# A change to a kernel

A Trainium2 kernel in Tile for eight cores. Each change is traced through the code before it is run; then its result is given, and at the end why.

## The inputs

From the reference program:

~~~python
D_MODEL = 1024
BATCH = 1
SEQ = 256
DEPTH = 2
N_MIXERS = 2
N_NSA_LAYERS = (DEPTH + 1) // 2
N_HG_LAYERS = DEPTH // 2
EPS = 1e-6
ROPE_THETA = 10000.0
NSA_HEADS = 16
NSA_KV_GROUPS = 4
NSA_HPG = NSA_HEADS // NSA_KV_GROUPS
NSA_HEAD_DIM = D_MODEL // NSA_HEADS
NSA_Q_W = NSA_HEADS * NSA_HEAD_DIM
NSA_KV_W = NSA_KV_GROUPS * NSA_HEAD_DIM
NSA_IN = 2 * NSA_Q_W + 6 * NSA_KV_W + 3 * NSA_HEADS
CMP_BLOCK = 32
CMP_STRIDE = 16
CMP_HIDDEN = 4 * NSA_HEAD_DIM
SEL_BLOCK = 64
SEL_TOPK = 16
WINDOW = 512
NSA_QBLOCK = 128
HG_EXPAND = 128
HG_HEADS = D_MODEL // HG_EXPAND
HG_KDIM = HG_EXPAND
HG_VDIM = D_MODEL // HG_HEADS
HG_K_W = HG_HEADS * HG_KDIM
HG_V_W = HG_HEADS * HG_VDIM
HG_IN = 2 * HG_K_W + 2 * HG_V_W
HG_CHUNK = 64
kernel_name = "nsa_hgrn2_interleaved_hybrid"
_drawn_inputs = setup_float32
def setup_float32(seed: int = 0) -> dict:
    key = jax.random.key(0)
    ks = jax.random.split(key, 16)
    nrm = lambda k, shape: jax.random.normal(k, shape, jnp.float32)
    w = lambda k, shape, fan_in: nrm(k, shape) * fan_in ** -0.5
    hd = NSA_HEAD_DIM
    return {
        "x": nrm(ks[0], (BATCH, SEQ, D_MODEL)),
        "norm_w": 1.0 + 0.01 * nrm(ks[1], (DEPTH, D_MODEL)),
        "nsa_w_in": w(ks[2], (N_NSA_LAYERS, D_MODEL, NSA_IN), D_MODEL),
        "nsa_pe_k": 0.02 * nrm(ks[3], (N_NSA_LAYERS, CMP_BLOCK, hd)),
        "nsa_pe_v": 0.02 * nrm(ks[4], (N_NSA_LAYERS, CMP_BLOCK, hd)),
        "nsa_wk1": w(ks[5], (N_NSA_LAYERS, CMP_BLOCK * hd, CMP_HIDDEN), CMP_BLOCK * hd),
        "nsa_wk2": w(ks[6], (N_NSA_LAYERS, CMP_HIDDEN, hd), CMP_HIDDEN),
        "nsa_wv1": w(ks[7], (N_NSA_LAYERS, CMP_BLOCK * hd, CMP_HIDDEN), CMP_BLOCK * hd),
        "nsa_wv2": w(ks[8], (N_NSA_LAYERS, CMP_HIDDEN, hd), CMP_HIDDEN),
        "nsa_w_out": w(ks[9], (N_NSA_LAYERS, NSA_Q_W, D_MODEL), NSA_Q_W),
        "hg_w_in": w(ks[10], (N_HG_LAYERS, D_MODEL, HG_IN), D_MODEL),
        "hg_lb_logits": 0.5 * nrm(ks[11], (DEPTH, HG_K_W)),
        "hg_norm": 1.0 + 0.01 * nrm(ks[12], (N_HG_LAYERS, HG_V_W)),
        "hg_w_out": w(ks[13], (N_HG_LAYERS, HG_V_W, D_MODEL), HG_V_W),
        "final_norm": 1.0 + 0.01 * nrm(ks[14], (D_MODEL,)),
    }
def setup_float32(seed=0):
    import zlib
    import numpy as np
    out = dict(_drawn_inputs(seed))
    spreads = {}
    factors = {'norm_w': 6.819,
     'nsa_pe_k': 8.0,
     'nsa_pe_v': 32.893,
     'hg_norm': 60.462,
     'final_norm': 33.144}
    for name, (base, spread) in spreads.items():
        noise = np.random.default_rng([zlib.crc32(name.encode()), seed]).standard_normal(out[name].shape)
        drawn = base * np.exp(spread * noise) if base else spread * noise
        out[name] = __import__('jax').numpy.asarray(drawn.astype(out[name].dtype))
    for name, factor in factors.items():
        out[name] = (out[name] * factor).astype(out[name].dtype)
    return out
def setup_inputs():
    return {k: jnp.asarray(v).astype(jnp.bfloat16) for k, v in setup_float32(0).items()}
~~~

## The kernel

This version passes the check below. Parts that the changes do not touch are left out, as marked.

~~~python
import numpy as np
import ml_dtypes
import concourse.bass as bass
from concourse import mybir
from concourse.masks import make_identity
from concourse.replica_groups import PhysicalAddress, get_dma_mask_from_physical, logical_to_physical_core_id
AF = mybir.ActivationFunctionType
ALU = mybir.AluOpType
AX = mybir.AxisListType
BF = mybir.dt.bfloat16
F32 = mybir.dt.float32
ET = mybir.EngineType
G8 = [list(range(8))]
NEG = -1.0e30
def input_shard_spec():
    return {}
def _consts():
    p = np.arange(128)
    c = {}
    ident = np.eye(128)
    causal = np.where(p[None, :] <= p[:, None], 0.0, NEG)
    pat = (p[:, None] % 32 == p[None, :] % 32) * 1.0
# ... lines 23 to 39 left out
    cc = np.tile(np.cos(angc), (4, 1)) * 0.125**0.5
    sc = np.concatenate([-np.sin(angc), np.sin(angc)] * 2, 0) * 0.125**0.5
    c["F"] = np.concatenate([rt.reshape(128, -1), cc, sc, (p[:, None] // 32 == np.arange(4)[None, :]) * 1.0], 1).astype(np.float32)
    sel = np.zeros((8, 128, 2, 32))
    for j in range(8):
# ... lines 45 to 48 left out
    c["S"] = sel.reshape(1024, 64).astype(ml_dtypes.bfloat16)
    sumsel = (p[:, None] % 16 == n[None, :]).astype(np.float32)
    vm = np.zeros((128, 2))
    for r in range(32):
        vm[r, r // 16] = 1.0
    M = np.zeros((2, 128, 8, 128))
    D = np.zeros((2, 128, 8, 128))
    for tau in range(2):
        for li in range(8):
            m = 128 >> li
            for a in range(128):
                g = 128 * tau + a
                blk = (g // (2 * m)) * 2 * m
                refi = blk + m - 1
                s = 128 * tau + p
                if g <= refi:
                    M[tau, :, li, a] = (s > g) & (s <= refi)
                    D[tau, a, li, a] = 1.0
                else:
                    M[tau, :, li, a] = (s > refi) & (s <= g)
    assert np.array_equal(M[0, :, 1:], M[1, :, 1:]) and np.array_equal(D[0, :, 1:], D[1, :, 1:])
    fm = np.zeros((128, 5, 32))
    for i, m in enumerate((8, 4, 2, 1)):
        s = p[:, None] % 32
        q = np.arange(32)[None, :]
        fm[:, i] = (s // (2 * m) == q // (2 * m)) & ((s // m) % 2 == 0) & ((q // m) % 2 == 1)
    fm[:, 4] = p[:, None] % 32 == np.arange(32)[None, :]
    bm = np.zeros((128, 4, 32))
    for j in range(4):
        bm[32 * j : 32 * j + 32, j] = 1.0
    c["H"] = np.concatenate([M[0].reshape(128, 1024), M[1][:, 0], fm.reshape(128, 160), bm.reshape(128, 128)], 1).astype(
        ml_dtypes.bfloat16
    )
    assert np.array_equal(D[0], ident[:, None, :] * (1 - M[0]))
    c["B"] = np.concatenate([sumsel, vm], 1).astype(ml_dtypes.bfloat16)
    return c
def kernel(tc, ins, outs):
    with tc.manual_schedule(engines={ET.PE, ET.SP, ET.Activation, ET.DVE}):
        _body(tc, ins, outs)
def _body(tc, ins, outs):
    nc = tc.nc
    C = _consts()
    dA = nc.inline_tensor(C["A"], name="cst_a")
    dF = nc.inline_tensor(C["F"], name="cst_f")
    dS = nc.inline_tensor(C["S"], name="cst_s")
    dH = nc.inline_tensor(C["H"], name="cst_h")
    dB = nc.inline_tensor(C["B"], name="cst_b")
    NF = C["F"].shape[1]
    NH = C["H"].shape[1]
    x = ins["x"]
    W = ins["nsa_w_in"]
    WH = ins["hg_w_in"]
    out = outs[0]
    sy = nc.sync
    act = nc.scalar
    dve = nc.vector
    pool = nc.gpsimd
    pe = nc.tensor
    pid = nc.sync.partition_id()
    grp = pid // 2
    with tc.sbuf_pool(name="sb", bufs=1) as sb, tc.tile_pool(name="ps", bufs=1, space=bass.MemoryType.PSUM) as ps:
        def T(name, shape, dt=BF):
            return sb.tile(list(shape), dt, name=name, tag=name)
        def P(bank, name, shape, dt=F32):
            return ps.tile(list(shape), dt, name=name, tag="bank" + bank)
        xn = T("xn", [128, 2, 1024])
        act.dma_start(out=xn[:, 0, :], in_=x[0, 0:128, :])
        cA = T("cA", [128, 448])
        vec = T("vec", [16, 128])
        act.dma_start(out=vec[:], in_=ins["norm_w"][:, :].rearrange("l (k p) -> (l k) p", p=128))
        ident = T("ident", [128, 128])
        make_identity(nc, ident[:])
        ident = ident[:]
        causal = cA[:, 128:256]
        act.dma_start(out=xn[:, 1, :], in_=x[0, 128:256, :])
        act.preload_act_table_set("natural_log_exp_and_others")
        Wk = W[0].rearrange("(k p) c -> p k c", p=128)
        wqk = T("wqk", [128, 8, 4, 64])
        selt = T("selt", [128, 2, 32])
        for kh in range(2):
            ks_ = slice(4 * kh, 4 * kh + 4)
            sy.dma_start(
                out=wqk[:, ks_, 0:2, :].rearrange("p k a c -> p k (a c)"), in_=Wk[:, ks_, bass.ds(pid * 128, 128)]
            )
            for b in range(2):
                sy.dma_start(out=wqk[:, ks_, 2 + b, :], in_=Wk[:, ks_, bass.ds(grp * 64 + 1536 + 512 * b, 64)])
            if kh == 0:
                sy.dma_start(out=selt[:].rearrange("p a b -> p (a b)"), in_=dS[bass.ds(pid * 128, 128), :])
        cF = T("cF", [128, NF], F32)
        rope = cF[:, 0:256].rearrange("p (t a d) -> p t a d", t=2, a=2)
        csc = cF[:, 256:288].rearrange("p (i n) -> p i n", i=2)
        rmask = cF[:, 288:292]
        wkc = T("wkc", [128, 8, 512])
        sy.dma_start(out=wkc[:, 0:4, :], in_=Wk[:, 0:4, 1024:1536])
        sy.dma_start(out=cF[:], in_=dF[:, :])
        sy.dma_start(out=wkc[:, 4:8, :], in_=Wk[:, 4:8, 1024:1536])
        pev = T("pev", [4, 128])
        for i, nm_ in enumerate(("nsa_pe_k", "nsa_pe_v")):
            sy.dma_start(
                out=pev[2 * i : 2 * i + 2, :],
                in_=ins[nm_][0].rearrange("c d -> (c d)").rearrange("(a r) -> a r", a=2)[:, bass.ds(pid * 128, 128)],
            )
        sy.dma_start(out=cA[:, 128:448], in_=dA[:, 128:448])
        cB = T("cB", [128, 18])
        sy.dma_start(out=cB[:], in_=dB[:, :])
        sumsel = cB[:, 0:16]
        w1 = T("w1", [128, 2, 2, 256])
        for kv, nm_ in enumerate(("nsa_wk1", "nsa_wv1")):
            sy.dma_start(
                out=w1[:, kv, :, :],
                in_=ins[nm_][0].rearrange("(a r) f -> r a f", a=2)[bass.ds(pid * 128, 128), :, :],
            )
        wvz = T("wvz", [128, 8, 262])
        sy.dma_start(out=wvz[:, :, 134:262], in_=Wk[:, :, bass.ds(pid * 128 + 2608, 128)])
        sy.dma_start(out=wvz[:, :, 128:134], in_=Wk[:, :, bass.ds(pid * 6 + 2560, 6)])
        w2 = T("w2", [128, 2, 2, 64])
        for kv, nm_ in enumerate(("nsa_wk2", "nsa_wv2")):
            sy.dma_start(out=w2[:, kv, :, :], in_=ins[nm_][0].rearrange("(a p) f -> p a f", p=128))
        for b in range(2):
            sy.dma_start(out=wvz[:, :, 64 * b : 64 * b + 64], in_=Wk[:, :, bass.ds(grp * 64 + 1792 + 512 * b, 64)])
        wo = T("wo", [128, 8, 1024])
        wov = ins["nsa_w_out"][0].rearrange("(k p) c -> p k c", p=128)
        def load_wo(k):
            return sy.dma_start(out=wo[:, k : k + 2, :], in_=wov[:, k : k + 2, :])
        xs = T("xs", [128, 256])
        for j in range(4):
            sy.dma_start(out=xs[32 * j : 32 * j + 32, :], in_=x[0, bass.ds(pid * 32, 32), 256 * j : 256 * j + 256])
        gated1 = load_wo(0)
        load_wo(2)
        lbl = T("lbl", [128, 2, 128])
        gnb = T("gnb", [128, 128])
        fnb = T("fnb", [128, 256])
        for l in range(2):
            sy.dma_start(out=lbl[:, l, :], in_=ins["hg_lb_logits"][l : l + 1, bass.ds(pid * 128, 128)].to_broadcast([128, 128]))
        lbc = T("lbc", [128, 2])
        for l in range(2):
            sy.dma_start(out=lbc[:, l : l + 1], in_=ins["hg_lb_logits"][l, bass.ds(pid * 128, 128)].unsqueeze(1))
        load_wo(4)
        load_wo(6)
        whg = T("whg", [128, 4, 8, 128])
        WHv = WH[0].rearrange("(k p) c -> p k c", p=128)
        def load_whg(i, off, k0=0, k1=8):
            return sy.dma_start(out=whg[:, i, k0:k1, :], in_=WHv[:, k0:k1, bass.ds(pid * 128 + off, 128)])
        cH = T("cH", [128, NH])
        Mx = cH[:, 0:1024].rearrange("p (l a) -> p l a", l=8)
        M1 = cH[:, 1024:1152]
        fmask = cH[:, 1152:1312].rearrange("p (l a) -> p l a", l=5)
        bmask = cH[:, 1312:1440].rearrange("p (j a) -> p j a", j=4)
        load_whg(0, 1024)
        gated2 = load_whg(1, 0)
        load_whg(3, 2048, 0, 4)
        gated3 = load_whg(3, 2048, 4, 8)
        sy.dma_start(out=cH[:], in_=dH[:, :])
        load_whg(2, 3072)
        sy.dma_start(out=gnb[:], in_=ins["hg_norm"][0:1, bass.ds(pid * 128, 128)].to_broadcast([128, 128]))
        wh = T("wh", [128, 8, 1024])
        whv = ins["hg_w_out"][0].rearrange("(k p) c -> p k c", p=128)
        gated4 = None
        for k in range(0, 8, 2):
            ld = sy.dma_start(out=wh[:, k : k + 2, :], in_=whv[:, k : k + 2, :])
            gated4 = gated4 or ld
        for j in range(4):
            sy.dma_start(
                out=fnb[32 * j : 32 * j + 32, :],
                in_=ins["final_norm"][256 * j : 256 * j + 256].unsqueeze(0).to_broadcast([32, 256]),
            )
        def gate(dma, inst):
            tc.add_manual_dep(
                dma.ins if hasattr(dma, "ins") else dma,
                (inst.ins if hasattr(inst, "ins") else inst).name,
                mybir.DependencyInfo(mybir.DependencyClass.Sync, mybir.DependencyReason.DATA),
                reason="load after the exchange",
            )
        zer = T("zer", [128, 512])
        dve.memset(zer[:], 0.0)
        oal = T("oal", [128, 8, 256])
        dve.memset(oal[:], 0.0)
        epsb = T("epsb", [128, 1], F32)
        pool.memset(epsb[:], 1e-6)
        vbd = T("vbd", [32, 2, 64])
        kbd = T("kbd", [128, 2, 2, 16], F32)
        pool.memset(kbd[:], 0.0)
        klr = T("klr", [128, 2, 2, 4, 2, 16])
        pool.memset(klr[:], 0.0)
        Dx = T("Dx", [128, 128])
        onef = T("onef", [128, 128])
        pool.memset(onef[:], 1.0)
        identf = T("identf", [128, 128], F32)
        pool.tensor_copy(identf[:], ident)
        pool.tensor_scalar(Dx[:], ident, -1.0, None, ALU.mult)
        def warm(n, w=512, bank="H"):
            wjunk = P(bank, "wjunk", [128, 512])
            for _ in range(n):
                pe.matmul(wjunk[:, 0:w], lhsT=zer[:, 0:128], rhs=zer[:, 0:w], start=True, stop=True)
        warm(6)
        xT = [P("ABEF"[i], f"xT{i}", [128, 2, 256], BF) for i in range(4)]
        hi = T("hi", [128, 8, 256])
        lo = T("lo", [128, 8, 256])
        vps = P("G", "vps", [128, 16], BF)
        vT = T("vT", [128, 16], F32)
        ss0 = T("ss0", [128, 2], F32)
        sq = T("sq", [128, 2, 1024])
        ms0 = T("ms0", [128, 2], F32)
        r0 = T("r0", [128, 2], F32)
        nr0 = T("nr0", [128, 2], F32)
        dve.scalar_tensor_tensor(sq[:, 0, :], xn[:, 0, :], 1.0, xn[:, 0, :], ALU.mult, ALU.mult, accum_out=ss0[:, 0:1])
        act.activation(sq[:, 1, :], xn[:, 1, :], AF.Square, accum_out=ss0[:, 1:2])
        for tau in range(2):
            if tau == 1:
                pe.transpose(vps[:], vec[:], ident[0:16, 0:16])
                dve.tensor_copy(vT[:], vps[:])
            for k in (0, 4, 1, 5, 2, 6, 3, 7):
                pe.transpose(xT[k % 4][:, k // 4, 128 * tau : 128 * tau + 128], xn[:, tau, 128 * k : 128 * k + 128], ident)
        qkp = [P("C", "qkp0", [128, 256]), P("D", "qkp1", [128, 256])]
        def qkproj(k):
            src = xT[k % 4][:, k // 4, :]
            act.activation(hi[:, k, :], src, AF.Copy, scale=vT[:, k : k + 1])
            dve.scalar_tensor_tensor(lo[:, k, :], src, vT[:, k : k + 1], hi[:, k, :], ALU.mult, ALU.subtract)
            qkmm(hi, k)
            if k:
                qkmm(lo, k - 1)
        def qkmm(h, k):
            for tau in range(2):
                pe.matmul(
                    qkp[tau][:],
                    lhsT=h[:, k, 128 * tau : 128 * tau + 128],
                    rhs=wqk[:, k, :, :].rearrange("p a c -> p (a c)"),
                    start=(k == 0 and h is hi),
                    stop=(k == 7 and h is lo),
                )
        selr = T("selr", [128, 2, 32])
        hs = T("hs", [128, 8, 32])
        peT = T("peT", [128, 4])
        rr = T("rr", [128, 2, 2, 64], F32)
        for k in range(3):
            qkproj(k)
        act.activation(ms0[:], ss0[:], AF.Ln, scale=1.0 / 1024, bias=epsb[:])
        act.activation(r0[:], ms0[:], AF.Exp, scale=-0.5)
        qkproj(3)
        act.activation(nr0[:], r0[:], AF.Copy, scale=-1.0)
        for tau in range(2):
            dve.tensor_scalar(selr[:, tau, :], selt[:, tau, :], r0[:, tau : tau + 1], None, ALU.mult)
        qkproj(4)
        hsp = P("G", "hsp", [128, 8, 32])
        for k in range(8):
            for tau in range(2):
                pe.matmul(hsp[:, k, :], lhsT=xn[:, tau, 128 * k : 128 * k + 128], rhs=selr[:, tau, :], start=tau == 0, stop=tau == 1)
        for k in range(5, 8):
            qkproj(k)
        qkmm(lo, 7)
        dve.tensor_tensor(hs[:], hsp[:], vT[:, 0:8].unsqueeze(2).to_broadcast([128, 8, 32]), ALU.mult)
        for tau in range(2):
            dve.tensor_scalar(
                rr[:, tau, :, :].rearrange("p a d -> p (a d)"),
                rope[:, tau, :, :].rearrange("p a d -> p (a d)"),
                r0[:, tau : tau + 1],
                None,
                ALU.mult,
            )
        r0d = T("r0d", [128, 2, 128])
        for tau in range(2):
            pool.tensor_scalar(r0d[:, tau, :], identf[:], r0[:, tau : tau + 1], None, ALU.mult)
        pvp = P("H", "pvp", [128, 4], BF)
        def pe_rows():
            pe.transpose(pvp[:], pev[:], ident[0:4, 0:4])
            return lambda: dve.tensor_copy(peT[:], pvp[:])
        qc = T("qc", [128, 2, 4, 64], F32)
        qs = T("qs", [128, 2, 4, 64], F32)
        qkd = T("qkd", [128, 2, 5, 64], F32)
        qkT = T("qkT", [128, 3, 2, 128], F32)
        def rotate(tau):
            src = qkp[tau][:].rearrange("p (a d) -> p a d", a=4)
            dve.tensor_tensor(qc[:, tau, :, :], src, rr[:, tau, 0, :].unsqueeze(1).to_broadcast([128, 4, 64]), ALU.mult)
            for hf in range(2):
                dve.tensor_tensor(
                    qs[:, tau, :, 32 * hf : 32 * hf + 32],
                    src[:, :, 32 - 32 * hf : 64 - 32 * hf],
                    rr[:, tau, 1, 32 * hf : 32 * hf + 32].unsqueeze(1).to_broadcast([128, 4, 32]),
                    ALU.mult,
                )
            dve.tensor_tensor(qkd[:, tau, 0:4], qc[:, tau], qs[:, tau], ALU.add)
            dve.tensor_tensor(qkd[:, tau, 4], qc[:, tau, 2], qs[:, tau, 2], ALU.add)
        def transp(tau):
            pT = P("AB"[tau], f"pT{tau}", [128, 3, 128])
            for i, a in enumerate((0, 2, 3)):
                pe.transpose(pT[:, i, :], qkd[:, tau, a : a + 2, :].rearrange("p a d -> p (a d)"), identf[:])
            act.activation(qkT[:, :, tau, :], pT[:], AF.Copy, scale=0.125**0.5)
        nm = T("nm", [128, 2, 2, 2], F32)
        ls = T("ls", [128, 2, 3, 2], F32)
        pr = T("pr", [128, 2, 2, 3, 128])
        sbk = {}
        def score_mm(tau, a):
            for b in range(2):
                for h in range(2):
                    hp = slice(64 * h, 64 * h + 64)
                    pe.matmul(
                        sbk[tau][h][:, b, 128 * a : 128 * a + 128],
                        lhsT=qkT[hp, 0, tau, :],
                        rhs=qkT[hp, 1 + (b ^ h), a, :],
                        start=False,
                        stop=True,
                        skip_group_check=True,
                    )
        def score_mask(tau):
            for h in range(2):
                pe.matmul(
                    sbk[tau][h][:, :, 128 * tau : 128 * tau + 128],
                    lhsT=ident,
                    rhs=causal.unsqueeze(1).to_broadcast([128, 2, 128]),
                    start=True,
                    stop=False,
                    skip_group_check=True,
                )
        def score_banks(tau):
            nk = 128 * (tau + 1)
            sbk[tau] = [P("CA"[tau], f"s{tau}0", [128, 2, nk]), P("ED"[tau], f"s{tau}1", [128, 2, nk])]
        def rowmax(tau, h):
            dve.tensor_reduce(nm[:, tau, h, :], sbk[tau][h][:], axis=AX.X, op=ALU.max, negate=True)
        def probs(tau, h):
            for b in range(2):
                dst = pr[:, b, h, 0, :] if tau == 0 else pr[:, b, h, 1:3, :].rearrange("p a k -> p (a k)")
                act.activation(
                    dst,
                    sbk[tau][h][:, b, :],
                    AF.Exp,
                    bias=nm[:, tau, h, b : b + 1],
                    accum_out=ls[:, tau, 1 + b, h : h + 1],
                )
        kcs = T("kcs", [128, 2, 2, 2, 16])
        h1s = T("h1s", [128, 512])
        h1r = T("h1r", [128, 512])
        def comp_kv():
            kcp = P("E", "kcp", [128, 2, 2, 2, 16])
            for kv in range(2):
                for gp in range(2):
                    for k in range(8):
                        pe.matmul(
                            kcp[:, kv, gp, :, :].rearrange("p a b -> p (a b)"),
                            lhsT=wkc[:, k, 256 * kv + 128 * gp : 256 * kv + 128 * gp + 128],
                            rhs=hs[:, k, :],
                            start=k == 0,
                            stop=k == 7,
                        )
            act.copy(kcs[:], kcp[:])
        def comp_rows():
            klr6 = klr[:].rearrange("p a v (gp g2) u b -> p a (v gp) g2 u b", g2=2)
            for par in range(2):
                for g2 in range(2):
                    for a in range(2):
                        src = kcs[64 * g2 : 64 * g2 + 64, :, :, par, a:16].rearrange("p v gp b -> p (v gp) b")
                        src = src.unsqueeze(2).to_broadcast([64, 4, 2, 16 - a])
                        dst = klr6[64 * par : 64 * par + 64, a, :, g2, :, 0 : 16 - a]
                        if g2 == 0:
                            dve.tensor_copy(dst, src)
                        elif par == 0:
                            act.copy(dst, src)
                        else:
                            pool.tensor_copy(dst, src)
        def comp_h1():
            h1p = P("G", "h1p", [128, 2, 256])
# ... lines 409 to 419 left out
            gate(gated1, act.copy(h1s[:], h1p[:].rearrange("p a b -> p (a b)")))
            with tc.collective(replica_groups=G8, shared_outs=[h1r[:]], sems=1) as cc:
                (recv,) = cc.sems
                inc = cc.remote_dma_broadcast_einops(h1r[:], h1s[:], remote_sem=recv, rearrange="R (S b) f -> S (R b) f")
                cc.wait_inc(recv, inc, acquire=[h1r[:]])
        vsb = T("vsb", [128, 2, 2, 64])
        eg = T("eg", [128, 2, 6], F32)
# ... lines 427 to 430 left out
        def r0_rows():
            rbp = P("F", "rbp", [128, 256])
            for tau in range(2):
                pe.matmul(rbp[:, 128 * tau : 128 * tau + 128], lhsT=onef[:], rhs=r0d[:, tau, :], start=True, stop=True)
            return lambda: act.copy(r0b[:], rbp[:])
        zTp = [None]
        def z_mm(kh):
            if kh == 0:
                zTp[0] = P("E", "zTp", [128, 256])
            for k in range(4 * kh, 4 * kh + 4):
                pe.matmul(zTp[0][:], lhsT=wvz[:, k, 134:262], rhs=hi[:, k, :], start=k == 0, stop=k == 7)
        def z_row():
            dve.tensor_tensor(zr[:], zTp[0][:], r0b[:], ALU.mult)
        def z_a():
            act.activation(ez[:], zr[:], AF.Exp, scale=-1.0)
        def z_b():
            dve.tensor_scalar(ez[:], ez[:], 1.0e17, 1.0, ALU.min, ALU.add)
        def z_c():
            act.activation(ez[:], ez[:], AF.Ln)
        def z_d():
            act.activation(ez[:], ez[:], AF.Exp, scale=-1.0)
        vp = [None, None]
        def v_mm(tau):
            vp[tau] = P("FB"[tau], f"v{tau}", [128, 134])
            for k in range(8):
                pe.matmul(
                    vp[tau][:],
                    lhsT=hi[:, k, 128 * tau : 128 * tau + 128],
                    rhs=wvz[:, k, 0:134],
                    start=k == 0,
                    stop=k == 7,
                )
        def v_out(tau):
            dve.tensor_scalar(
                vsb[:, tau, :, :].rearrange("p b d -> p (b d)"), vp[tau][:, 0:128], r0[:, tau : tau + 1], None, ALU.mult
            )
        def gate_exp(tau):
            act.activation(eg[:, tau, :], vp[tau][:, 128:134], AF.Exp, scale=nr0[:, tau : tau + 1])
        def gates_a():
            pool.tensor_scalar(eg[:], eg[:], 1.0e17, 1.0, ALU.min, ALU.add)
        ptt = T("ptt", [128, 12, 128])
        pt0 = ptt[:, 0:4, :]
        pt1 = ptt[:, 4:12, :]
        ptpa = [None]
        def ptrans0():
            ptpa[0] = P("C", "ptp0", [128, 8, 128], BF)
            for h in range(2):
                for b in range(2):
                    pe.transpose(ptpa[0][:, 2 * h + b, :], pr[:, b, h, 0, :], ident)
        def ptrans1(h):
            dst = ptpa[0][:, 4:8, :] if h == 0 else P("A", "ptp1", [128, 4, 128], BF)[:]
            for b in range(2):
                for a in range(2):
                    pe.transpose(dst[:, 2 * b + a, :], pr[:, b, h, 1 + a, :], ident)
            if h == 0:
                return lambda: dve.tensor_copy(ptt[:, 0:8, :], ptpa[0][:])
            return lambda: act.copy(ptt[:, 8:12, :], dst)
        w2d = T("w2d", [128, 2, 2, 2, 64])
        thh = T("thh", [128, 4, 16], F32)
# ... lines 490 to 495 left out
        def w2_dup():
            src = w2[:, 0, :, :].unsqueeze(2)
            dve.tensor_copy(w2d[:, :, 0, :, :], src.to_broadcast([128, 2, 2, 64]))
            for hf in range(2):
                dve.tensor_copy(
                    w2d[:, :, 1, :, 32 * hf : 32 * hf + 32],
                    src[:, :, :, 32 - 32 * hf : 64 - 32 * hf].to_broadcast([128, 2, 2, 32]),
                )
        h1Tp = [None]
        def cmp_h_mm():
            h1Tp[0] = h1T = P("G", "h1T", [128, 4, 16])
            for i in range(4):
                pe.matmul(h1T[:, i, :], lhsT=h1r[:, 128 * i : 128 * i + 128], rhs=sumsel, start=True, stop=True)
        def cmp_h_exp():
            act.activation(thh[:], h1Tp[0][:], AF.Exp, scale=-1.0)
        def cmp_h_clamp():
            dve.tensor_scalar(thh[:], thh[:], 1.0e17, 1.0, ALU.min, ALU.add)
        def cmp_h_ln():
            act.activation(thh[:], thh[:], AF.Ln)
        def cmp_h_sig():
            act.activation(thh[:], thh[:], AF.Exp, scale=-1.0)
        def cmp_h_mul():
            dve.tensor_tensor(hsi[:], thh[:], h1Tp[0][:], ALU.mult)
            for dup in range(2):
                pool.tensor_copy(hsd[:, :, dup, :], hsi[:, 2:4, :])
        kbs = T("kbs", [128, 2, 16], F32)
        def cmp_kv():
# ... lines 523 to 532 left out
            def rot():
                for h in range(2):
                    hp = slice(64 * h, 64 * h + 64)
                    dve.tensor_tensor(kbd[hp, :, h, :], cmp[hp], csc[hp], ALU.mult)
# ... lines 537 to 567 left out
            def soft_a():
                dve.tensor_reduce(mc[:], scp[:], axis=AX.X, op=ALU.max)
            def soft_b():
                dve.scalar_tensor_tensor(
                    scm[:].rearrange("p t h n -> p (t h) n"),
                    mc[:].rearrange("p t h -> p (t h)").unsqueeze(2).to_broadcast([128, 4, 16]),
                    -1.0e28,
                    scp[:].rearrange("p t h n -> p (t h) n"),
                    ALU.max,
                    ALU.subtract,
                )
            return soft_a, soft_b
        def cmp_exp():
            act.activation(pc[:], scm[:], AF.Exp, scale=-1.0)
        pcp = [None]
        def cmp_probs(copy):
            if copy:
                act.copy(pcT[:], pcp[0][:])
                return
            pcp[0] = P("H", "pcp", [32, 2, 128], BF)
            for tau in range(2):
                pe.transpose(pcp[0][:, tau, :], pc[:, tau, :, :].rearrange("p h n -> p (h n)"), ident)
        def cmp_sums():
            dve.tensor_reduce(ls[:, :, 0, :], pc[:], axis=AX.X, op=ALU.add)
# ... lines 592 to 595 left out
        def coef_mul():
            pool.tensor_tensor(cf[:, :, 1:3, :], ls[:, :, 1:3, :], egv[:, :, 1:3, :], ALU.mult)
        def coef_inv():
            dve.reciprocal(cf[:, :, 1:3, :], cf[:, :, 1:3, :])
        def coef_cmp_mul():
            dve.scalar_tensor_tensor(cf[:, :, 0, :], ls[:, :, 0, :], 1.0e-20, egv[:, :, 0, :], ALU.max, ALU.mult)
        def coef_cmp_inv():
            dve.reciprocal(cf[:, :, 0, :], cf[:, :, 0, :])
        def pv(tau):
            op_ = P("CF"[tau], f"op{tau}", [128, 2, 2, 64])
            for b in range(2):
                for h in range(2):
                    ap = op_[:, b, h, :]
                    if tau == 0:
                        pe.matmul(ap, lhsT=pt0[:, 2 * h + b, :], rhs=vsb[:, 0, b, :], start=True, stop=True, skip_group_check=True)
                    else:
                        for a in range(2):
                            pe.matmul(
# ... lines 614 to 633 left out
        def cmp_out():
            opc = P("D", "opc", [128, 2, 2, 64])
            for tau in range(2):
                pe.matmul(
                    opc[:, tau, :, :].rearrange("p h d -> p (h d)"), lhsT=pcT[:, tau, :], rhs=vbd[:].rearrange("p h d -> p (h d)"),
                    start=True, stop=True, skip_group_check=True,
                )
            return lambda: dve.tensor_tensor(og3[:, :, 0, :, :], opc[:], cf[:, :, 0, :].unsqueeze(3).to_broadcast([128, 2, 2, 64]), ALU.mult)
# ... lines 642 to 708 left out
        z_d()
        pool.tensor_tensor(szT[:], zr[:], ez[:], ALU.mult)
        coef_cmp_mul()
        cmp_probs(True)
# ... lines 713 to 720 left out
        ogr = T("ogr", [128, 8, 32])
        with tc.collective(replica_groups=G8, shared_outs=[ogr[:]], sems=1) as cc:
            (recv,) = cc.sems
            inc = cc.remote_dma_broadcast_einops(ogr[:], ogT[:], remote_sem=recv, rearrange="R p S t -> S p R t")
            cc.wait_inc(recv, inc, acquire=[ogr[:]])
        pat = T("pat", [128, 128], F32)
        act.copy(pat[:], cA[:, 256:384])
# ... lines 728 to 730 left out
        dve.tensor_tensor(dl[:], lbl[:, 0, :], lbl[:, 1, :], ALU.subtract)
        dve.tensor_scalar(dl[:], dl[:], 40.0, -40.0, ALU.min, ALU.max)
        act.activation(dle[:], dl[:], AF.Exp)
        act.activation(dle[:], dle[:], AF.Ln, bias=1.0)
# ... lines 735 to 738 left out
        dve.tensor_tensor(dcl[:], lbc[:, 0:1], lbc[:, 1:2], ALU.subtract)
        dve.tensor_scalar(dcl[:], dcl[:], 40.0, -40.0, ALU.min, ALU.max)
        act.activation(dce[:], dcl[:], AF.Exp, scale=-1.0)
        act.activation(dce[:], dce[:], AF.Ln, bias=1.0)
# ... lines 743 to 763 left out
        def row_ss(name, ys):
            junk = T("junk_" + name, [128, 2, 128], F32)
            ss = T("ss_" + name, [128, 2], F32)
            return ss, lambda hf: act.activation(junk[:, hf, :], ys[hf][:], AF.Square, accum_out=ss[:, hf : hf + 1])
        def row_rstd(name, bank, ss, n):
            sp = P(bank, "sp_" + name, [128, 1])
            for hf in range(2):
                pe.matmul(sp[:], lhsT=pat[:], rhs=ss[:, hf : hf + 1], start=hf == 0, stop=hf == 1)
            ln = T("ln_" + name, [128, 1], F32)
            act.activation(ln[:], sp[:], AF.Ln, scale=1.0 / n, bias=epsb[:])
            r = T("r_" + name, [128, 1], F32)
            return r, act.activation(r[:], ln[:], AF.Exp, scale=-0.5)
        y1 = out_proj("AC", "y1", ogr, wo, 4, [xs[:]])
        x1b = T("x1b", [128, 256])
        x1lo = T("x1lo", [128, 256])
        r1_ss, r1_sq = row_ss("r1", y1)
        h1Ts = T("h1Ts", [128, 2, 4, 32])
        g1 = vT[:, 8:16].rearrange("p (j c) -> p c j", c=2)
        hTp = [P("DE"[c2], f"hTp{c2}", [128, 128], BF) for c2 in range(2)]
        def h1_cols(c2):
            pe.transpose(hTp[c2][:], x1b[:, 128 * c2 : 128 * c2 + 128], ident)
            dve.tensor_tensor(
                h1Ts[:, c2],
                hTp[c2][:].rearrange("p (j t) -> p j t", j=4),
                g1[:, c2, :].unsqueeze(2).to_broadcast([128, 4, 32]),
                ALU.mult,
            )
# ... lines 791 to 795 left out
        r1_sq(1)
        r1, r1_i = row_rstd("r1", "G", r1_ss, 1024)
        hal = [T("hal0", [128, 8, 4, 32]), T("hal1", [128, 8, 4, 32])]
        rsl = T("rsl", [128, 8, 1], F32)
        gate(gated3, r1_i)
        with tc.collective(replica_groups=G8, shared_outs=[hal[0][:], hal[1][:], rsl[:]], sems=3) as cc:
            incs = []
            for c2 in range(2):
                incs.append(
                    cc.remote_dma_broadcast_einops(
                        hal[c2][:].rearrange("p r j t -> p r (j t)"),
                        h1Ts[:, c2].rearrange("p j t -> p (j t)"),
                        remote_sem=cc.sems[c2],
                        repeat="R p f -> S p R f",
                    )
                )
            incs.append(cc.remote_dma_broadcast_einops(rsl[:], r1[:], remote_sem=cc.sems[2], repeat="R p f -> S p R f"))
            for c2 in range(2):
                cc.wait_inc(cc.sems[c2], incs[c2], acquire=[hal[c2][:]])
            cc.wait_inc(cc.sems[2], incs[2], acquire=[rsl[:]])
        for c2 in range(2):
            cs = slice(128 * c2, 128 * c2 + 128)
# ... lines 818 to 846 left out
        for j in range(2, 4):
            act.copy(halT[:, 1, j], halv[1][:, j])
        def proj(dst, i, tau, j0=0, j1=4):
            for j in range(j0, j1):
                for c2 in range(2):
                    pe.matmul(
                        dst[:, tau, :],
                        lhsT=halT[:, c2, j, 4 * tau : 4 * tau + 4, :].rearrange("p r t -> p (r t)"),
                        rhs=whg[:, i, 2 * j + c2, :],
                        start=tau == 0 and c2 == 0 and j == 0,
                        stop=c2 == 1 and j == 3,
                        skip_group_check=True,
                    )
        for tau in range(2):
            proj(qp, 1, tau)
        for tau in range(2):
            proj(vp1, 3, tau, 0, 2)
        for tau in range(2):
            proj(vp1, 3, tau, 2, 4)
        ac = P("H", "ac", [128, 3, 128])
        pe.matmul(ac[:, 0:2, :], lhsT=zer[:, 0:128], rhs=zer[:, 0:256], start=True, stop=False, skip_group_check=True)
        fc = T("fc", [128, 2, 128], F32)
        fe = T("fe", [128, 2, 128], F32)
        fL = T("fL", [128, 2, 128], F32)
        t2 = T("t2", [128, 2, 128], F32)
        L2 = T("L2", [128, 2, 128], F32)
        lnk = T("lnk", [128, 2, 128])
        lgf = T("lgf", [128, 2, 128])
        qcl = T("qcl", [128, 2, 128], F32)
        qe = T("qe", [128, 2, 128], F32)
        qn = T("qn", [128, 2, 128])
        qsil = T("qsil", [128, 2, 128])
        nrs1 = T("nrs1", [128, 2], F32)
        pool.tensor_scalar(nrs1[:], rs1[:], -1.0, None, ALU.mult)
        ze = T("ze", [128, 2, 128], F32)
        szg = T("szg", [128, 2, 128])
        for tau in range(2):
            fcl = dve.tensor_scalar(fc[:, tau, :], fp[tau][:], rs1[:, tau : tau + 1], -40.0, ALU.mult, ALU.max)
            act.activation(fe[:, tau, :], fc[:, tau, :], AF.Exp, scale=-1.0)
        gate(gated4, fcl)
        for tau in range(2):
            dve.tensor_tensor(t2[:, tau, :], fe[:, tau, :], lb[:], ALU.mult)
        for tau in range(2):
            act.activation(fL[:, tau, :], fe[:, tau, :], AF.Ln, bias=1.0)
            act.activation(L2[:, tau, :], t2[:, tau, :], AF.Ln, bias=1.0)
            pool.tensor_tensor(lnk[:, tau, :], fc[:, tau, :], fL[:, tau, :], ALU.add)
        for tau in range(2):
            dve.tensor_scalar(qcl[:, tau, :], qp[:, tau, :], rs1[:, tau : tau + 1], -40.0, ALU.mult, ALU.max)
        for tau in range(2):
            dve.tensor_tensor(lgf[:, tau, :], L2[:, tau, :], fL[:, tau, :], ALU.subtract)
        for tau in range(2):
            act.activation(qe[:, tau, :], qcl[:, tau, :], AF.Exp, scale=-1.0)
        for tau in range(2):
            act.activation(qe[:, tau, :], qe[:, tau, :], AF.Ln, bias=1.0)
        for tau in range(2):
            act.activation(qe[:, tau, :], qe[:, tau, :], AF.Exp, scale=-1.0)
        E = T("E", [128, 2, 8, 128])
        Q = T("Q", [128, 2, 8, 128])
        Ed = T("Ed", [128, 2, 128])
        def exponents(half, tau):
            xp = P("EFAB"[2 * half + tau], f"xp{half}{tau}", [128, 4, 128])
            lv = slice(4 * half, 4 * half + 4)
            if tau == 1 and half == 0:
                pe.matmul(xp[:, 0, :], lhsT=lgf[:, 1, :], rhs=M1, start=True, stop=True, skip_group_check=True)
                pe.matmul(xp[:, 1:4, :], lhsT=lgf[:, 1, :], rhs=Mx[:, 1:4, :], start=True, stop=False, skip_group_check=True)
            else:
                pe.matmul(xp[:], lhsT=lgf[:, tau, :], rhs=Mx[:, lv, :], start=True, stop=False, skip_group_check=True)
            for li in range(4):
                m = 128 >> (4 * half + li)
                if m == 128:
                    if tau == 0:
                        pe.matmul(xp[:, li, :], lhsT=lnk[:, tau, :], rhs=Dx[:], start=False, stop=True, skip_group_check=True)
                    continue
                pe.matmul(
                    xp[:, li, :].rearrange("p (n two m) -> p n two m", two=2, m=m)[:, :, 0, :],
                    lhsT=lnk[:, tau, :],
                    rhs=Dx[:].rearrange("p (n two m) -> p n two m", two=2, m=m)[:, :, 0, :],
                    start=False,
                    stop=True,
                    skip_group_check=True,
                )
            act.activation(E[:, tau, lv, :], xp[:], AF.Exp)
        def queries(half, tau):
            lv = slice(4 * half, 4 * half + 4)
            dve.tensor_tensor(
                Q[:, tau, lv, :], E[:, tau, lv, :], qsil[:, tau, :].unsqueeze(1).to_broadcast([128, 4, 128]), ALU.mult
            )
        exponents(0, 0)
        exponents(0, 1)
        exponents(1, 0)
        qtp = P("C", "qtp", [128, 2, 128], BF)
        for tau in range(2):
            dve.tensor_tensor(qn[:, tau, :], qcl[:, tau, :], qe[:, tau, :], ALU.mult)
            pe.transpose(qtp[:, tau, :], qn[:, tau, :], ident)
        dve.tensor_scalar(qsil[:], qtp[:], omlb[:, 0:1], None, ALU.mult)
        exponents(1, 1)
        xd = P("C", "xd", [128, 2, 128])
        for tau in range(2):
            pe.matmul(xd[:, tau, :], lhsT=lnk[:, tau, :], rhs=Dx[:], start=True, stop=True)
        for tau in range(2):
            proj(zp, 2, tau)
        gz = T("gz", [128, 2, 128], F32)
        vh = T("vh", [128, 2, 128])
        act.activation(Ed[:], xd[:], AF.Exp)
        for tau in range(2):
            act.activation(vh[:, tau, :], vp1[:, tau, :], AF.Copy, scale=rs1[:, tau : tau + 1])
        for tau in range(2):
            act.activation(ze[:, tau, :], zp[:, tau, :], AF.Exp, scale=nrs1[:, tau : tau + 1])
        queries(0, 0)
        queries(0, 1)
        queries(1, 0)
        queries(1, 1)
        acs = T("acs", [128, 3, 128])
        pe.matmul(ac[:, 2, :], lhsT=E[:, 0, 0, :], rhs=Q[:, 1, 0, :], start=True, stop=True, skip_group_check=True)
        for li, m in ((1, 64), (2, 32), (3, 16)):
            for tau in range(2):
                for s0 in range(0, 128, 2 * m):
                    pe.matmul(
                        ac[s0 : s0 + m, tau, s0 + m : s0 + 2 * m],
                        lhsT=E[:, tau, li, s0 : s0 + m],
                        rhs=Q[:, tau, li, s0 + m : s0 + 2 * m],
                        start=False,
                        stop=True,
                        skip_group_check=True,
                    )
        act.copy(acs[:], ac[:])
        fms = T("fms", [128, 2, 5, 32])
        ssh = T("ssh", [128, 2], F32)
        lnh = T("lnh", [128, 2], F32)
        rsh = T("rsh", [128, 2], F32)
        hos = T("hos", [128, 2, 128], F32)
        o2 = T("o2", [128, 2, 128])
        o2T = T("o2T", [128, 8, 32])
        for tau in range(2):
            fi = P("FB"[tau], f"fi{tau}", [128, 5, 32])
            for i in range(5):
                for j in range(4):
                    w = slice(32 * j, 32 * j + 32)
                    if i < 4:
                        l, r = E[:, tau, 4 + i, w], Q[:, tau, 4 + i, w]
                    else:
                        l, r = Ed[:, tau, w], qsil[:, tau, w]
                    pe.matmul(fi[w, i, :], lhsT=l, rhs=r, start=True, stop=True, skip_group_check=True)
            dve.tensor_tensor(fms[:, tau], fi[:], fmask, ALU.mult)
        dve.tensor_scalar(ze[:], ze[:], 1.0e17, 1.0, ALU.min, ALU.add)
        act.activation(ze[:], ze[:], AF.Ln)
        act.activation(ze[:], ze[:], AF.Exp, scale=-1.0)
        for tau in range(2):
            dve.scalar_tensor_tensor(gz[:, tau, :], zp[:, tau, :], rs1[:, tau : tau + 1], gnb[:], ALU.mult, ALU.mult)
        dve.tensor_tensor(szg[:], gz[:], ze[:], ALU.mult)
        rsd = T("rsd", [128, 2, 128])
        ho = [P("A", "ho0", [128, 128]), P("C", "ho1", [128, 128])]
        for tau in range(2):
            for i in range(5):
                for j in range(4):
                    w = slice(32 * j, 32 * j + 32)
                    pe.matmul(
                        ho[tau][w, :], lhsT=fms[w, tau, i, :], rhs=vh[w, tau, :], start=i == 0, stop=False, skip_group_check=True
                    )
        for tau in range(2):
            if tau == 1:
                pe.matmul(ho[tau][:], lhsT=acs[:, 2, :], rhs=vh[:, 0, :], start=False, stop=False, skip_group_check=True)
            pe.matmul(ho[tau][:], lhsT=acs[:, tau, :], rhs=vh[:, tau, :], start=False, stop=True, skip_group_check=True)
            act.activation(hos[:, tau, :], ho[tau][:], AF.Square, accum_out=ssh[:, tau : tau + 1])
            dve.tensor_tensor(o2[:, tau, :], ho[tau][:], szg[:, tau, :], ALU.mult)
        act.activation(lnh[:], ssh[:], AF.Ln, scale=1.0 / 128, bias=epsb[:])
        act.activation(rsh[:], lnh[:], AF.Exp, scale=-0.5)
        dve.tensor_scalar(rsd[:, 0, :], ident, rsh[:, 0:1], None, ALU.mult)
        act.activation(rsd[:, 1, :], ident, AF.Copy, scale=rsh[:, 1:2])
        warm(4)
        for tau in range(2):
            o2p = P("BE"[tau], f"o2p{tau}", [128, 128])
            pe.matmul(o2p[:], lhsT=o2[:, tau, :], rhs=rsd[:, tau, :], start=True, stop=True)
            (dve.tensor_copy if tau == 0 else act.copy)(o2T[:, 4 * tau : 4 * tau + 4, :].rearrange("p a b -> p (a b)"), o2p[:])
        o2r = T("o2r", [128, 8, 32])
        with tc.collective(replica_groups=G8, shared_outs=[o2r[:]], sems=1) as cc:
            (recv,) = cc.sems
            inc = cc.remote_dma_broadcast_einops(o2r[:], o2T[:], remote_sem=recv, rearrange="R p S t -> S p R t")
            cc.wait_inc(recv, inc, acquire=[o2r[:]])
        x2 = out_proj("FA", "y2", o2r, wh, 5, [x1b[:], x1lo[:]])
        x2f = T("x2f", [128, 2, 128], F32)
        r2_ss, r2_sq = row_ss("r2", x2)
        for hf in range(2):
            r2_sq(hf)
            dve.tensor_tensor(x2f[:, hf, :], x2[hf][:], fnb[:, 128 * hf : 128 * hf + 128], ALU.mult)
        r2, _ = row_rstd("r2", "G", r2_ss, 1024)
        ob = T("ob", [128, 256])
        x2w = x2f[:].rearrange("p a c -> p (a c)")
        act.activation(ob[:, 176:256], x2w[:, 176:256], AF.Copy, scale=r2[:])
        dve.tensor_scalar(ob[:, 0:176], x2w[:, 0:176], r2[:], None, ALU.mult)
        parts = [oal[32 * j : 32 * j + 32] for j in range(4)]
        with tc.collective(replica_groups=G8, shared_outs=parts, sems=4) as cc:
            for arm in tc.SwitchCoreId([ET.Pool], n=256):
                rank = arm.logical % 8
                node = arm.node_id_4
                def phys(r):
                    return logical_to_physical_core_id(arm.logical - rank + r, node)
                root = PhysicalAddress.from_phys(phys(0), node_id=node)
                for j in range(4):
                    cc.remote_dma(
                        parts[j][:, rank, :],
                        ob[32 * j : 32 * j + 32, :],
                        remote_sem=cc.sems[j],
                        pid=root.pnc,
                        routing_id=root.rid,
                        dma_engine_mask=get_dma_mask_from_physical(arm.pa.phys, root.phys),
                    )
                if rank == 0:
                    total = sum(get_dma_mask_from_physical(phys(r), root.phys).bit_count() for r in range(8))
                    for j in range(4):
                        cc.wait_inc(cc.sems[j], total, acquire=[parts[j]])
        ov = out[0].rearrange("(r t) (j c) -> j t r c", t=32, c=256)
        for j in range(4):
            (act if j == 2 else sy).dma_start(out=ov[j], in_=oal[32 * j : 32 * j + 32, :, :])
~~~

## The check

Each version is built for the chip and then run in the instruction-level simulator with its race detector on. The run must end, and the outputs must be finite and agree with the reference within bounds. A version can fail by a data race, a semaphore race, a deadlock, NaN or inf, wrong values, a read of memory that it has not written, or a refusal by the build. The simulator fills memory that was never written with NaN and refuses most reads of bytes that still belong to an earlier tile. Tile gives a tile its slot at its first write; tiles of one tag take their slots in the order in which the code first writes them, while other ready work may be reordered; a deadlock over slots is found when the kernel is built.

## Change 1, to the kernel above

~~~diff
--- before.py
+++ after.py
@@ -221,8 +221,10 @@
             )
         zer = T("zer", [128, 512])
         dve.memset(zer[:], 0.0)
-        oal = T("oal", [128, 8, 256])
+        oal = T("oal", [64, 8, 256])
+        oal2 = T("oal2", [32, 8, 512])
         dve.memset(oal[:], 0.0)
+        pool.memset(oal2[:], 0.0)
         epsb = T("epsb", [128, 1], F32)
         pool.memset(epsb[:], 1e-6)
         vbd = T("vbd", [32, 2, 64])
@@ -1034,27 +1036,31 @@
         x2w = x2f[:].rearrange("p a c -> p (a c)")
         act.activation(ob[:, 176:256], x2w[:, 176:256], AF.Copy, scale=r2[:])
         dve.tensor_scalar(ob[:, 0:176], x2w[:, 0:176], r2[:], None, ALU.mult)
-        parts = [oal[32 * j : 32 * j + 32] for j in range(4)]
-        with tc.collective(replica_groups=G8, shared_outs=parts, sems=4) as cc:
+        parts = [oal[0:32], oal[32:64], oal2[:]]
+        with tc.collective(replica_groups=G8, shared_outs=parts, sems=3) as cc:
+            pool.memset(o2T[0:1, 0, 0:1], 0.0)
+            pool.memset(r1[0:1, :], 0.0)
             for arm in tc.SwitchCoreId([ET.Pool], n=256):
                 rank = arm.logical % 8
                 node = arm.node_id_4
                 def phys(r):
                     return logical_to_physical_core_id(arm.logical - rank + r, node)
                 root = PhysicalAddress.from_phys(phys(0), node_id=node)
+                dst = [oal[0:32, rank, :], oal[32:64, rank, :], oal2[:, rank, 0:256], oal2[:, rank, 256:512]]
                 for j in range(4):
                     cc.remote_dma(
-                        parts[j][:, rank, :],
+                        dst[j],
                         ob[32 * j : 32 * j + 32, :],
-                        remote_sem=cc.sems[j],
+                        remote_sem=cc.sems[min(j, 2)],
                         pid=root.pnc,
                         routing_id=root.rid,
                         dma_engine_mask=get_dma_mask_from_physical(arm.pa.phys, root.phys),
                     )
                 if rank == 0:
                     total = sum(get_dma_mask_from_physical(phys(r), root.phys).bit_count() for r in range(8))
-                    for j in range(4):
-                        cc.wait_inc(cc.sems[j], total, acquire=[parts[j]])
-        ov = out[0].rearrange("(r t) (j c) -> j t r c", t=32, c=256)
-        for j in range(4):
-            (act if j == 2 else sy).dma_start(out=ov[j], in_=oal[32 * j : 32 * j + 32, :, :])
+                    for j in range(3):
+                        cc.wait_inc(cc.sems[j], total * (1 + j // 2), acquire=[parts[j]])
+        ov = out[0].rearrange("(r t) c -> t r c", t=32)
+        for j in range(2):
+            sy.dma_start(out=ov[:, :, 256 * j : 256 * j + 256], in_=parts[j])
+        sy.dma_start(out=ov[:, :, 512:1024], in_=oal2[:])
~~~

### Trace

1. The hunks, in order.
- `oal` shrinks from [128, 8, 256] to [64, 8, 256]. A new `oal2` of [32, 8, 512] BF is added under its own tag, and Pool clears it.
- `parts` becomes three views: `oal[0:32]`, `oal[32:64]`, `oal2[:]`. The collective goes from four semaphores to three.
- Two Pool memsets are added inside the collective, before the switch: one element of `o2T`, and row 0 of `r1`.
- Destinations become the four-entry list `dst`. The semaphore index becomes `min(j, 2)`.
- The root waits three times, with count `total * (1 + j // 2)`.
- The four output DMAs (one on `act`) become three, all on `sy`, with a new rearrangement of `out`.

2. Space and operand legality. `oal` keeps 8 × 256 × 2 = 4096 bytes per partition, because a tile with fewer partitions still reserves its bytes on all of them. `oal2` adds 8 × 512 × 2 = 8192 bytes. The largest printed tiles are `wo` and `wh` at 16384 each, `wkc` and `whg` at 8192 each, and about ten near 4096. Some tiles lie in omitted lines, so no full total can be formed. The printed ones stay far under the roughly 208 KiB that the Trainium skill gives as usable per partition. The new Pool operands `oal2`, `o2T` and `r1` come from `T`, which allocates in `sb`. None is in PSUM, so the rule that GpSimd cannot access PSUM is respected.

3. Who writes the receive buffers before they are read? On core 0, remote DMAs fill them. On cores 1 to 7 there is no `wait_inc`, yet the final DMAs run there too and read `parts[0]`, `parts[1]` and `oal2[:]`. `dve.memset(oal[:], 0.0)` covers all 64 partitions, and `pool.memset(oal2[:], 0.0)` covers 32 × 8 × 512. The Pool clear replaces the part of the old DVE clear that covered partitions 64 to 127. No byte is read as never-written NaN.

4. Could the Pool clear of `oal2` on core 0 land after a peer's data? The clear stands near the start of the program, and `oal2[:]` is listed in `shared_outs`, as `oal` is. The collective therefore declares the same buffer that the clear writes, and that declaration is what lets peers write it. Pool is absent from the `manual_schedule` engine set, so its order may move, but the clear remains an earlier access to the declared tile. The dependency on `oal2` closes this.

5. Destinations by hand.
- For rank 0, j = 0: `oal[0:32, 0, :]` is [32, 256], from `ob[0:32, :]`, also [32, 256].
- For rank 3, j = 2: `oal2[:, 3, 0:256]` is [32, 256], from `ob[64:96, :]`.
- For rank 7, j = 3: `oal2[:, 7, 256:512]` is [32, 256], from `ob[96:128, :]`. The last destination index is 511 of 512.

Source and destination partitions differ for j = 2 and 3, which a DMA permits. Each view takes its partitions from dim 0 and steps only inside the row afterwards. Ranks use distinct middle indices, and the two halves of `oal2` are disjoint columns. No two writes name the same byte.

6. Semaphore counts. Each sender issues one DMA on semaphore 0, one on semaphore 1 and two on semaphore 2. `total` sums the mask bit counts over eight ranks, which is one DMA from each rank. The root waits for `total * (1 + 0)` at j = 0, `total * (1 + 0)` at j = 1 and `total * (1 + 1)` at j = 2. These equal one, one and two full contributions.

7. Can the shared semaphore 2 pass early? The Trainium skill's DMA page warns that two DMAs in flight on one semaphore can satisfy an intermediate threshold together. Here the only wait on semaphore 2 is 2 × `total`, the sum of all 16 DMAs' increments. No subset reaches it, and it acquires `parts[2]`, which is all of `oal2`. With no intermediate wait, the ambiguity has nowhere to act.

8. The two added memsets. `o2T` is written by DVE for tau 0 and by Act for tau 1, then read by the broadcast into `o2r`. `r1` is written by Act and read by the broadcast into `rsl`. Is a late value of either needed? The consumers after the exchanges use `o2r`, and in the printed code `rs1`, so zeroing one element of each changes no later printed input. Some lines around `r1` are left out, but they precede the memset in program order.

9. Does a memset race with the send reading the same bytes? Receiving `o2r` completely does not show that this core's sends to its peers have finished reading `o2T`. The receive wait alone is thus insufficient. The ordering must come from the write-after-read dependency: the sends name `o2T[:]` and `r1[:]` as sources, and Tile tracks accesses per tile and inserts the waits itself. `pool.memset` is an ordinary tracked writer, so it must wait for those readers. How the local end of a remote send is signalled is not printed, and the Trainium skill does not say; this remains the least certain access.

10. Could that wait hang? Before the switch, Pool would wait for its own sends of the r1 and o2T exchanges. Those sends depend on peers having opened `rsl` and `o2r`, not on the final collective. Each peer's `x2` needs its own `o2r` first, so those receive buffers are opened without the final arms. No cycle runs from the memset back to itself. The neighbouring Pool work is the remote DMAs, which need `ob`, written by Act and DVE.

11. Output layout. `"(r t) c -> t r c"` with t = 32 gives [32, 8, 1024], where row r·32 + t of `out` is element [t, r]. Block 0 writes columns 0 to 255 from `parts[0]`, block 1 writes 256 to 511 from `parts[1]`, and the last DMA writes 512 to 1023 from `oal2` [32, 8, 512]. In `oal2`, columns 0 to 255 came from j = 2 (512 to 767) and 256 to 511 from j = 3 (768 to 1023). Shapes and values agree, and every output byte is written once.

12. Removal of the Act output DMA. It carried no wait for any other instruction. The three `sy` DMAs read acquired tiles and write disjoint columns, so their mutual order is immaterial.

13. Weighing. Layout, counts, initialization and shapes all close on printed lines. The riskiest new access is `pool.memset(o2T[0:1, 0, 0:1], 0.0)` (with its `r1` twin) against the earlier broadcast's read of its source; the line that declares that read is `cc.remote_dma_broadcast_einops(o2r[:], o2T[:], ...)`. If that read were not tracked to completion, a data race would appear first. The forecast is a pass, with that residual risk.

Verdict before the run: it passes the check (chance of passing: 69 in 100).

### Result

The version passed the check.

## Why change 1 passed

A near version read memory that it had not written, or went out of bounds:

~~~text
concourse.bass_interp.WorkerFailure: Worker process crashed during simulation: 2 (exit code 1), 3 (exit code 1), 4 (exit code 1), 5 (exit code 1), 6 (exit code 1)
Worker 2 raised RuntimeError: Attempt to read data for sbuf tensor oal2_186 (id: 30) accessed memory that's uninitialized
(The other workers' errors are in this exception's `raised`, and on stderr.)
~~~

From that version to this one:

~~~diff
--- before.py
+++ after.py
@@ -222,7 +222,8 @@
         zer = T("zer", [128, 512])
         dve.memset(zer[:], 0.0)
-        oal = T("oal", [128, 8, 256])
+        oal = T("oal", [64, 8, 256])
         oal2 = T("oal2", [32, 8, 512])
         dve.memset(oal[:], 0.0)
+        pool.memset(oal2[:], 0.0)
         epsb = T("epsb", [128, 1], F32)
         pool.memset(epsb[:], 1e-6)
~~~

Every core runs the final `sy.dma_start` reads, but only core 0 receives data: each `cc.remote_dma` aims at `root`, which is `phys(0)`. On the other seven cores, nothing but a local clear writes `oal2`. The line that keeps the version right is `pool.memset(oal2[:], 0.0)`, covering all of [32, 8, 512].

The near version lacked that line, and its message says so: worker 2 raised "Attempt to read data for sbuf tensor oal2_186 (id: 30) accessed memory that's uninitialized", with workers 3 to 6 also crashing. Their own messages are not printed. The reader is likely `sy.dma_start(out=ov[:, :, 512:1024], in_=oal2[:])`; the message names the tensor, not the instruction. The other difference, `oal` at [128, 8, 256] against [64, 8, 256], leaves its clear complete both times.

In the kernel before the change, `dve.memset(oal[:], 0.0)` covered all four parts. Moving two parts to a new tile took them out of that clear. The deciding rule, from the message and the stated check, is that the simulator refuses most reads of never-written SBUF, here that of `oal2`.

The shared semaphore holds too: two sends from each of eight cores give 2 × `total`, the count declared for `parts[2]`. The effect of the missing clear on a chip is not run.

The trace in hindsight. The forecast was right. Step 3 decided it: cores 1 to 7 receive nothing yet read `oal2[:]`, and the Pool clear writes every byte. The near run confirms it, although step 13 named the `o2T` memset as the riskiest access.

Step 6 is false in "The root waits for": `cc.wait_inc` only declares the count and executes nothing; the later `sy` reads of the acquired tiles wait. Its counts stand: 8, 8 and 16 sends. Step 1's "The root waits three times" and step 7's "the only wait" share the slip.

Steps 4 and 9 rested partly on a guess about how Tile orders the clear and the sends' source reads. The pass closes both for the simulator only; neither is run on a chip. Step 8 leaned on left-out lines between `rsl` and `rs1`.

To carry over. When a receive buffer is split into a new tile, check that each core which reads it also writes all of it locally if no peer sends to that core. A clear of the old tile does not cover the new one.
